# A change to a kernel

A Trainium2 kernel in Tile. Each change is traced through the code before it is run; then its result is given, and at the end why.

## The inputs

From the reference program:

~~~python
D_MODEL = 1024
BATCH = 1
SEQ = 512
DEPTH = 2
D_MIX = D_MODEL
SB_HEAD_DIM = 64
SB_HEADS = (D_MIX // 2) // SB_HEAD_DIM
SB_WIDTH = SB_HEADS * SB_HEAD_DIM
SB_BLOCK = 128
GLA_HEADS = 4
GLA_DV = (D_MIX // 2) // GLA_HEADS
GLA_DK = GLA_DV // 2
GLA_K_WIDTH = GLA_HEADS * GLA_DK
GLA_V_WIDTH = GLA_HEADS * GLA_DV
GLA_RANK = 16
GLA_GATE_NORM = 16.0
GLA_CHUNK = 64
D_IN_PROJ = 3 * SB_WIDTH + 2 * GLA_K_WIDTH + 2 * GLA_V_WIDTH + GLA_RANK
N_GROUPS = 4
EXPERTS_PER_GROUP = 8
TOP_K_IN_GROUP = 2
D_EXPERT = 256
N_MOD = 6
EPS = 1e-6
kernel_name = "hybrid_sb_gla_hmoe_adaln"
_drawn_inputs = setup_inputs
def setup_inputs(seed: int = 0) -> dict:
    key = jax.random.key(seed)
    ks = jax.random.split(key, 20)
    f32 = jnp.float32
    nrm = lambda k, shape, s: jax.random.normal(k, shape, f32) * s
    L, D = DEPTH, D_MODEL
    return {
        "x": nrm(ks[0], (BATCH, SEQ, D), 1.0),
        "c": nrm(ks[1], (BATCH, D), 1.0),
        "w_ada": nrm(ks[2], (L, D, N_MOD * D), 0.5 * D ** -0.5),
        "b_ada": nrm(ks[3], (L, N_MOD * D), 0.02),
        "norm_mix": 1.0 + nrm(ks[4], (L, D), 0.02),
        "norm_ffn": 1.0 + nrm(ks[5], (L, D), 0.02),
        "w_in": nrm(ks[6], (L, D, D_IN_PROJ), D ** -0.5),
        "w_gk2": nrm(ks[7], (L, GLA_RANK, GLA_K_WIDTH), GLA_RANK ** -0.5),
        "b_gk": 2.0 + nrm(ks[8], (L, GLA_K_WIDTH), 0.1),
        "q_gain": 1.0 + nrm(ks[9], (L, SB_HEAD_DIM), 0.02),
        "k_gain": 1.0 + nrm(ks[10], (L, SB_HEAD_DIM), 0.02),
        "gla_gain": 1.0 + nrm(ks[11], (L, GLA_DV), 0.02),
        "w_out": nrm(ks[12], (L, D_MIX, D), D_MIX ** -0.5),
        "w_router_grp": nrm(ks[13], (L, D, N_GROUPS), D ** -0.5),
        "b_router_grp": nrm(ks[14], (L, N_GROUPS), 0.01),
        "w_router_exp": nrm(ks[15], (L, D, N_GROUPS * EXPERTS_PER_GROUP), D ** -0.5),
        "b_router_exp": nrm(ks[16], (L, N_GROUPS * EXPERTS_PER_GROUP), 0.01),
        "w_gate": nrm(ks[17], (L, N_GROUPS, EXPERTS_PER_GROUP, D, D_EXPERT), D ** -0.5),
        "w_up": nrm(ks[18], (L, N_GROUPS, EXPERTS_PER_GROUP, D, D_EXPERT), D ** -0.5),
        "w_down": nrm(ks[19], (L, N_GROUPS, EXPERTS_PER_GROUP, D_EXPERT, D), D_EXPERT ** -0.5),
    }
def setup_inputs(seed=0):
    import zlib
    import numpy as np
    out = dict(_drawn_inputs(seed))
    spreads = {}
    factors = {'norm_mix': 4.057,
     'norm_ffn': 3.149,
     'b_gk': 3.142,
     'q_gain': 8.0,
     'k_gain': 7.466,
     'gla_gain': 7.547,
     'b_router_grp': 5.635,
     'b_router_exp': 4.292}
    for name, (base, spread) in spreads.items():
        noise = np.random.default_rng([zlib.crc32(name.encode()), seed]).standard_normal(out[name].shape)
        drawn = base * np.exp(spread * noise) if base else spread * noise
        out[name] = __import__('jax').numpy.asarray(drawn.astype(out[name].dtype))
    for name, factor in factors.items():
        out[name] = (out[name] * factor).astype(out[name].dtype)
    return out
~~~

## The kernel

This version passes the check below. Parts that the changes do not touch are left out, as marked.

~~~python
import math
from contextlib import ExitStack
import concourse.bass as bass
import concourse.tile as tile
from concourse import mybir
from concourse.bass import ds
from concourse._compat import with_exitstack
F = mybir.dt.float32
R = mybir.dt.float32r
BF = mybir.dt.bfloat16
I32 = mybir.dt.int32
U32 = mybir.dt.uint32
AF = mybir.ActivationFunctionType
OP = mybir.AluOpType
AX = mybir.AxisListType
PSUM = bass.MemoryType.PSUM
D, S, L = 1024, 512, 2
P = 128
NT, KT = S // P, D // P
EPS = 1e-6
SBW, GKW, GVW, RANK, NIN = 512, 256, 512, 16, 3088
NE, FE, CAP = 32, 256, 64
NX = 16
@with_exitstack
def hybrid_decoder_kernel(ctx, tc, x, c, w_ada, b_ada, norm_mix, norm_ffn, w_in, w_gk2, b_gk, q_gain,
# ... lines 26 to 28 left out
    const = ctx.enter_context(tc.tile_pool(name="const", bufs=1))
    tiny = ctx.enter_context(tc.tile_pool(name="tiny", bufs=2))
    dram = ctx.enter_context(tc.tile_pool(name="dram", bufs=1, space=bass.MemoryType.DRAM))
    V, A, G, T, SY = nc.vector, nc.scalar, nc.gpsimd, nc.tensor, nc.sync
    def slots(pool, tag, bufs, size):
        def get(shape, dt=F, name=None):
            n = 2 if dt == BF else 4
            for d in shape[1:]:
                n *= d
            assert n <= size, (tag, shape)
            return pool.tile(shape, dt, name=name or tag, tag=tag, bufs=bufs)
        return get
# ... lines 41 to 44 left out
    def psum_pool(name):
        if psum[0]:
            psum[0].__exit__(None, None, None)
        psum[:] = [tc.tile_pool(name=name, bufs=1, space=PSUM, reuse_waits="tile")]
        psum.append(psum[0].__enter__())
    def bank(name, tag, bufs, shape=None):
        return psum[1].tile(shape or [P, 512], F, name=name, tag=tag, bufs=bufs)
    def acc(name="acc"):
        return bank(name, "acc", 4)
    def att(name="att"):
        return bank(name, "att", 3)
    def misc(name="misc", shape=None):
        return bank(name, "misc", 1, shape)
    def mm(o, a, b, start, stop):
        T.matmul(o, a, b, start=start, stop=stop, skip_group_check=True)
    def pm(o, a, b, start, stop):
        tc.keep_in_program_order(T.matmul(o, a, b, start=start, stop=stop, skip_group_check=True))
    def keep_warm(b, n):
        ps = bank("warm", "y", 2)
        for _ in range(n):
            pm(ps[:, 0:b.shape[-1]], ident, b, True, True)
    def kept_dma(eng, o, a):
        tc.keep_in_program_order(eng.dma_start(o, a))
    def along(src, offset, n):
        return bass.AP(tensor=src.tensor, offset=src.offset + offset, ap=[[0, P], [1, n]])
    def split(src, hi, lo, eng=V):
        A.activation(hi, src, AF.Copy)
        eng.tensor_tensor(lo, src, hi.bitcast(F), op=OP.subtract)
    def rsqrt(o, a, eps, eng=A):
        V.tensor_scalar(a, a, eps, None, op0=OP.add)
        t = tiny.tile(list(o.shape), F, name="newton")
        if eng is A:
            A.activation(t, a, AF.Ln)
            A.activation(o, t, AF.Exp, scale=-0.5)
        else:
            tc.keep_in_program_order(eng.tensor_tensor(o, a, neg_half[:, 0:o.shape[1]], op=OP.pow))
        V.tensor_tensor(t, o, o, op=OP.mult)
        V.scalar_tensor_tensor(t, t, -0.5, a, op0=OP.mult, op1=OP.mult)
        V.scalar_tensor_tensor(o, t, 1.5, o, op0=OP.add, op1=OP.mult)
    def load_x(src, eng):
        xt = []
        v = src.rearrange("(t p) d -> p t d", p=P)
        for i in range(2):
            t = xq([P, 2, D], name="x")
            eng.dma_start(t, v[:, 2 * i:2 * i + 2])
            xt.append(t)
        return xt
    def dump(name, ap):
        if dbg is not None and name in dbg:
            SY.dma_start(dbg[name], ap)
    ints = gts([P, D], I32, name="ints")
    jp_i = ints[:, 0:128]
    G.iota(jp_i, pattern=[[1, P]], base=0, channel_multiplier=-1)
    jp = ints[:, 512:640].bitcast(F)
    V.tensor_copy(jp, jp_i)
    ident = const.tile([P, P], F, name="ident")
    V.tensor_scalar(ident, jp, 0.0, None, op0=OP.is_equal)
    nU = const.tile([P, P], R, name="nU")
    V.tensor_scalar(nU, jp, 0.0, -1.0, op0=OP.is_le, op1=OP.mult)
    n1 = const.tile([P, P], R, name="n1")
    V.tensor_scalar(n1, jp, 0.0, -1.0, op0=OP.mult, op1=OP.add)
    after = const.tile([P, P], F, name="after")
    V.tensor_scalar(after, jp, 0.0, None, op0=OP.is_gt)
    negm = const.tile([P, P], F, name="negm")
    V.tensor_scalar(negm, jp, 0.0, -30000.0, op0=OP.is_le, op1=OP.mult)
    ones = const.tile([P, P], F, name="ones")
    V.memset(ones, 1.0)
    neg_half = const.tile([P, NT], F, name="neg_half")
    V.memset(neg_half, -0.5)
    after_b = const.tile([P, P], BF, name="after_b")
    V.tensor_copy(after_b, after)
    ones_b = const.tile([P, P], BF, name="ones_b")
    V.memset(ones_b, 1.0)
    glam = const.tile([P, P], F, name="glam")
    V.tensor_scalar(glam, jp, 0.0, None, op0=OP.is_ge)
# ... lines 120 to 124 left out
    io_i = ints[:, 128:384]
    G.iota(io_i, pattern=[[1, 256]], base=0, channel_multiplier=0)
    iota = const.tile([P, 256], F, name="iota")
    V.tensor_copy(iota, io_i)
    iota16, iota144 = const.tile([P, 8], F, name="iota16"), const.tile([P, NE], F, name="iota144")
    V.tensor_scalar(iota16, iota[:, 0:8], -16.0, None, op0=OP.add)
    V.tensor_scalar(iota144, iota[:, 0:NE], -144.0, None, op0=OP.add)
    tok_i = ints[:, 407:407 + NT]
    G.iota(tok_i, pattern=[[P, NT]], base=1, channel_multiplier=1)
    tok = const.tile([P, NT], F, name="tok")
    V.tensor_copy(tok, tok_i)
    sid_i = ints[:, 384:400]
    G.iota(sid_i, pattern=[[P, NE // 2]], base=0, channel_multiplier=1)
    sid = const.tile([P, NE // 2], F, name="sid")
    V.tensor_scalar(sid, sid_i, -1.0, None, op0=OP.mult)
    thr_i = ints[:, 400:407]
    G.iota(thr_i, pattern=[[CAP, 7]], base=CAP, channel_multiplier=0)
    thr = const.tile([P, 7], F, name="thr")
    V.tensor_copy(thr, thr_i)
    reset = const.tile([P, 8, 64], BF, name="reset")
    V.memset(reset, 1.0)
    V.memset(reset[:, :, 0:1], 0.0)
    cT = const.tile([P, KT], F, name="cT")
    SY.dma_start(cT, c.rearrange("o (p k) -> p (o k)", k=KT))
    def load_rows():
        rows = rowt[0]([100, P], name="rows")
        for l in range(L):
            for i in range(2):
                r = 32 * l + 16 * i
                kept_dma(SY, rows[r:r + 16], b_ada[l, 3 * D * i:3 * D * i + 2 * D].rearrange("(r p) -> r p", p=P))
        kept_dma(SY, rows[64:80], norm_mix.rearrange("l (k p) -> (l k) p", p=P))
        kept_dma(SY, rows[80:96], norm_ffn.rearrange("l (k p) -> (l k) p", p=P))
        kept_dma(SY, rows[96:100], b_gk.rearrange("l (g p) -> (l g) p", p=P))
        ps = misc("cols")
        T.transpose(ps[:, 0:100], rows, ident[0:100, 0:100])
        V.tensor_copy(cols, ps[:, 0:100])
    def log_exp():
        tc.keep_in_program_order(A.preload_act_table_set("natural_log_exp_and_others"))
    log_exp()
    cs = ints[:, 640:896].bitcast(F).rearrange("p (k m) -> p k m", k=KT)
    ct1 = const.tile([P, KT], F, name="ct1")
    A.activation(ct1, cT, AF.Exp, scale=-1.0)
    A.activation(ct1, ct1, AF.Ln, bias=1.0)
    A.activation(ct1, ct1, AF.Exp, scale=-1.0)
    tc.keep_in_program_order(V.tensor_tensor(ct1, ct1, cT, op=OP.mult))
    V.tensor_copy(cs, ct1[:, :, None].to_broadcast([P, KT, 32]))
    xs = dram.tile([S, D], F, name="xs")
    xg = dram.tile([S, D], F, name="xg")
    mod = [const.tile([P, 6, KT], F, name=f"mod{l}") for l in range(L)]
    gates, gms, rowt = {}, {}, {}
    cols = const.tile([P, 100], F, name="cols")
# ... lines 176 to 178 left out
    halves = {}
    def ada(l, c0, n, raw, bank, at, tails=None):
        vec, half = c0 // D, c0 % D // 512
        src = w_ada[l].rearrange("(p k) n -> p k n", k=KT)
# ... lines 183 to 189 left out
        row = rowt[at]([P, n], name="row")
# ... lines 191 to 221 left out
    def modulation(l, vec, k, ps):
        ffn, scale = vec // 3, vec % 3
        m = mod[l][:, 2 * ffn + 1 - scale, k]
        V.tensor_tensor(m, ps[:, 0:k.stop - k.start], bias_r[:, l, 2 * ffn + scale, k], op=OP.add)
        if scale:
            V.scalar_tensor_tensor(m, m, 1.0, norm_r[:, ffn, l, k], op0=OP.add, op1=OP.mult)
            V.tensor_scalar(m, m, math.sqrt(D), None, op0=OP.mult)
    def tail(l, vec, rows, bank):
        ps = bank("sums")
# ... lines 231 to 233 left out
        v = dram.tile([2, 512], F, name=f"sums{l}{vec}")
        G.dma_start(v, rows[1][0::64])
        yield
        kp = const.tile([KT, P], F, name="kp", tag="kp")
# ... lines 238 to 240 left out
        ps = bank("modT")
# ... lines 242 to 244 left out
    def square(ss, xt, tt, q):
        junk = small([P, 512], BF, name="junk")
        A.activation(junk, xt[tt // 2][:, tt % 2, 512 * q:512 * q + 512], AF.Square, accum_out=ss[:, q, tt:tt + 1])
    def inv_rms(ss, eng=A):
        rs = tiny.tile([P, NT], F, name="rs")
        sm = tiny.tile([P, NT], F, name="sm")
        V.tensor_tensor(sm, ss[:, 0], ss[:, 1], op=OP.add)
        rsqrt(rs, sm, D * EPS, eng)
        return rs
    def mixer(l, xt, ss, x_src, pool, later):
# ... lines 255 to 263 left out
        s2 = slots(pool, "s2", 4, 2048)
# ... lines 265 to 283 left out
        gain = const.tile([P, 2], F, name="gain", tag="gain")
# ... lines 285 to 288 left out
        glag = const.tile([P, P], F, name="glag", tag="glag")
        G.dma_start(glag, along(gla_gain, l * P, P))
        wg2 = const.tile([RANK, GKW], F, name="wg2", tag="wg2")
        G.dma_start(wg2, w_gk2[l])
        lrT = const.tile([RANK, S], F, name="lrT", tag="lrT")
# ... lines 294 to 297 left out
        pin = tiny.tile([P, 1], F, name="pin")
        A.copy(pin, ss[:, 0, 0:1])
        tc.keep_in_program_order(A.preload_act_table_set("natural_log_exp_and_others"))
        rs = inv_rms(ss, G if l else A)
        xn = []
        for tt in range(NT):
# ... lines 304 to 311 left out
        def transposed(k):
            for g in first.get(k, ()):
                for _ in g:
                    pass
            ps = att("hT")
            for tt in range(NT):
                T.transpose(ps[:, P * tt:P * tt + P], xn[tt][:, P * k:P * k + P], ident)
            hf = s2([P, S], name="hf")
            V.tensor_scalar(hf, ps, mod[l][:, 0, k:k + 1], mod[l][:, 1, k:k + 1], op0=OP.mult, op1=OP.add)
            split(hf, hh[k // 4][:, k % 4], hl[k // 4][:, k % 4])
        mixt = {}
        def mixed(i):
            if i // 2 not in mixt:
                if i // 2 == 3:
                    t = htx([P, 2, 2, S], R, name="mixhl")
                    mixt[3] = (t[:, 0], t[:, 1])
                else:
                    mixt[i // 2] = (mixs([P, 2, S], R, name="mixh"), mixs([P, 2, S], R, name="mixl"))
            h, lo = mixt[i // 2]
            return h[:, i % 2], lo[:, i % 2]
# ... lines 332 to 334 left out
        def advance():
            c = chains.pop(0)
            if next(c, "end") != "end":
                chains.append(c)
        def project(cols, n, nb, finish, feature=False, lead=False):
            held, parts, banks = {}, {}, []
            def load(k):
                if k % 2 == 0:
                    if lead and k:
                        for g in first.get(k, ()):
                            next(g)
                    t = raw([P, 2, n], name="raw")
                    at = 0
                    for start, w in cols:
                        SY.dma_start(t[:, :, at:at + w], wv[:, k:k + 2, start:start + w])
                        at += w
                    held[k], held[k + 1] = t[:, 0], t[:, 1]
            def prep(k):
                if lead:
                    transposed(k)
                parts[k] = [whl([P, n], R, name="whl") for _ in range(2)]
                split(held.pop(k), *parts[k], G if k % 3 else V)
# ... lines 357 to 376 left out
        def sb_qk(g):
            def finish(banks):
                qk = sbq[g] = xq([P, NT, 8, 64], name="qk")
                so = tiny.tile([P, NT, 8], F, name="sqk")
                ss = tiny.tile([P, NT, 8], F, name="ssq")
# ... lines 382 to 392 left out
        def sb_v(g):
            n = 256 + RANK * g
            def finish(banks):
# ... lines 396 to 399 left out
                if g:
                    lr = tiny.tile([P, NT, RANK], F, name="lr")
# ... lines 402 to 410 left out
        def sb_attend(g):
# ... lines 412 to 483 left out
            seg = [(0, 2, 0, 0), (1, 1, 128, 128), (2, 0, 256, 256), (3, 0, 384, 128)]
            def values(pr):
                v = sbv[g]
                po = misc("pv")
                for n, (j, u, q0, c0) in enumerate(seg):
                    for i in range(2):
                        hd = 2 * pr + i
                        mm(po[64 * i:64 * i + 64, q0:512], v[:, j, 64 * hd:64 * hd + 64],
                           kept[hd][4][u][:, c0:c0 + 512 - q0], n == 0, n == 3)
                split(po, *mixed(2 * g + pr))
                done.add(2 * g + pr)
# ... lines 495 to 513 left out
        def gla_gates(g, q, k):
# ... lines 515 to 528 left out
            dec = tiny.tile([P, 8], F, name="dec")
# ... lines 530 to 541 left out
        def gla_qk(g):
            def finish(banks):
                q = gl([P, S], name="gq")
                k = gl([P, S], name="gk")
                A.copy(q, banks[0])
                V.tensor_copy(k, banks[1])
                chains.append(gla_gates(g, q, k))
            project([(3 * SBW + P * g, P), (3 * SBW + GKW + P * g, P)], 256, 2, finish, feature=True)
        def gla_vr(g):
            def finish(banks):
                gv = val([P, NT, 2, P], name="gv")
                gr = val([P, NT, 2, P], name="gr")
                for tt in range(NT):
                    A.copy(gv[:, tt].rearrange("p h d -> p (h d)"), banks[tt][:, 0:256])
                    V.tensor_copy(gr[:, tt].rearrange("p h d -> p (h d)"), banks[tt][:, 256:512])
                gvr[g] = (gv, gr)
                chains.append(gla_attend(g))
            project([(3 * SBW + 2 * GKW + 256 * g, 256), (3 * SBW + 2 * GKW + GVW + 256 * g, 256)], 512, NT, finish)
        def gla_attend(g):
# ... lines 561 to 606 left out
            for h in range(2):
# ... lines 608 to 617 left out
                so, ss = tiny.tile([P, NT], F, name="oso"), tiny.tile([P, NT], F, name="oss")
# ... lines 619 to 635 left out
            def load(n):
                if n % 2 == 0:
                    t = raw([P, 2, 512], name="raw")
                    SY.dma_start(t, wo[:, ks[n]:ks[n] + 2, cols])
                    held[n], held[n + 1], held[n, "raw"] = t[:, 0], t[:, 1], t
            def prep(n):
                if not xr:
                    xr.extend(load_x(x_src, G))
                if n % 2 == 0:
                    t = held[n, "raw"]
                    G.tensor_tensor(t, t, gates[l, 2][:, None, cols].to_broadcast([P, 2, 512]), op=OP.mult)
                parts[n] = (whl([P, 512], R, name="wh"), whl([P, 512], R, name="wl"))
                split(held.pop(n), *parts[n], G if n % 2 else V)
            def product(n, tt):
                mh, ml = mixed(ks[n])
                wh, wl = parts[n]
                t = slice(P * tt, P * tt + P)
                for j, (a, m) in enumerate(((mh[:, t], wh), (mh[:, t], wl), (ml[:, t], wh))):
                    mm(banks[tt], a, m, n == 0 and j == 0, n == len(ks) - 1 and j == 2)
            def add(tt):
                xc = xr[tt // 2][:, tt % 2, cols]
                V.tensor_tensor(xc, banks[tt], xc, op=OP.add)
                if ks[-1] == KT - 1:
                    square(ss, xr, tt, cch)
# ... lines 660 to 695 left out
        ss = tiny.tile([P, 2, NT], F, name="ss")
        for i, (weight, _, _, run) in enumerate(steps):
# ... lines 698 to 715 left out
        for _ in later:
            pass
        return xr, ss
    route = {}
    def router_weights(l, s2):
        for i in (2, 3):
            v = dram.tile([D], F, name=f"mod{l}{i}")
            G.dma_start(v.rearrange("(k p) -> p k", p=P), mod[l][:, i])
            G.dma_start(mod[l][:, i + 2], v.rearrange("(p k) -> p k", k=KT))
        wr = const.tile([P, KT, 36], F, name="wr", tag="wr")
        kept_dma(G, wr[:, :, 0:4], w_router_grp[l].rearrange("(k p) n -> p k n", p=P))
        kept_dma(G, wr[:, :, 4:36], w_router_exp[l].rearrange("(k p) n -> p k n", p=P))
        lc = const.tile([P, 36], F, name="lc", tag="lc")
        kept_dma(G, lc[:, 0:4], along(b_router_grp, l * 4, 4))
        kept_dma(G, lc[:, 4:36], along(b_router_exp, l * 32, 32))
        t = s2([P, KT, 36], name="lc")
        V.tensor_tensor(t, wr, mod[l][:, 3, :, None].to_broadcast([P, KT, 36]), op=OP.mult)
        sums = s2([P, 36], name="lcs")
        V.reduce_sum(sums, t.rearrange("p k e -> p e k"), axis=AX.X)
        ps = misc("lc")
        mm(ps[:, 0:36], ones, sums, True, True)
        V.tensor_tensor(lc, ps[:, 0:36], lc, op=OP.add)
        V.tensor_tensor(wr, wr, mod[l][:, 2, :, None].to_broadcast([P, KT, 36]), op=OP.mult)
        route[l] = [wr, lc, None]
    def logits(l, xt, ks, s2):
        wr, lc, lg = route[l]
        if lg is None:
            lg = route[l][2] = misc("lg", [P, NT, 36])
        for k in ks:
            ps = att("xT")
            for tt in range(NT):
                T.transpose(ps[:, P * tt:P * tt + P], xt[tt // 2][:, tt % 2, P * k:P * k + P], ident)
            t = s2([P, S], name="xT")
            (A.copy if k % 2 else V.tensor_copy)(t, ps)
            for tt in range(NT):
                mm(lg[:, tt], t[:, P * tt:P * tt + P], wr[:, k], tt == 0 and k == 0, k == KT - 1)
    def logits_of(l, xt, tt, s2):
        wr, lc, lg = route[l]
        ps = att("xT")
        for k in range(4, KT):
            T.transpose(ps[:, P * (k - 4):P * (k - 3)], xt[tt // 2][:, tt % 2, P * k:P * k + P], ident)
        t = s2([P, S], name="xT")
        (A.copy if tt % 2 else V.tensor_copy)(t, ps)
        for k in range(4, KT):
            mm(lg[:, tt], t[:, P * (k - 4):P * (k - 3)], wr[:, k], False, k == KT - 1)
    def moe(l, xt, ss, pool):
        wgu = slots(pool, "wgu", 5, 16384)
        wd = slots(pool, "wd", 4, 8192)
        g4 = slots(pool, "gT", 3, 4096)
        rows_ = slots(pool, "rows", 4, 4096)
        ot = slots(pool, "o", 2, 2048)
        ohl = slots(pool, "ohl", 4, 2048)
        ohs = slots(pool, "ohT", 1, 2048)
        s2 = slots(pool, "s2", 2, 2048)
        s1 = slots(pool, "s1", 4, 1024)
        queue = [(0, 0), (0, 1), (0, 2), (0, 3), (1, 0), (1, 1), (0, 4), (1, 2), (1, 3)]
        for i in range(0, NE, 2):
            queue += [(0, e) for e in (i + 5, i + 6) if e < NE] + [(1, e) for e in (i + 4, i + 5) if e < NE]
        loaded = {}
        def load_expert(which, src):
            if which:
                t = wd([P, 2048], name="wd")
                SY.dma_start(t, src(w_down).rearrange("(p k) n -> p (k n)", p=P))
            else:
                t = wgu([P, 2, 2048], name="wgu")
                for h, w in enumerate((w_gate, w_up)):
                    SY.dma_start(t[:, h], src(w).rearrange("(p k) n -> p (k n)", p=P))
            return t
        def load_weights(n):
            for _ in range(min(n, len(queue))):
                w, e = queue.pop(0)
                loaded[w, e] = load_expert(w, lambda src: src[l, e // 8, e % 8])
        load_weights(9)
        wr, lc, lg = route.pop(l)
        rs = inv_rms(ss)
        for tt in range(NT):
            xn = rows_([P, KT, P], name="xn")
            A.activation(xn, xt[tt // 2][:, tt % 2].rearrange("t (p k) -> t k p", k=KT), AF.Copy, scale=rs[:, tt:tt + 1])
            kept_dma(G, xg[P * tt:P * tt + P, :], xn.rearrange("t k p -> t (k p)"))
        def t3(n, name, dt=F):
            return pool.tile([P, NT, n], dt, name=name)
        def b3(ap, n):
            return ap.to_broadcast([P, NT, n])
        def ib(n, src=iota):
            return src[:, None, 0:n].to_broadcast([P, NT, n])
        lo = t3(36, "lo")
        for tt in range(NT):
            V.scalar_tensor_tensor(lo[:, tt], lg[:, tt], rs[:, tt:tt + 1], lc, op0=OP.mult, op1=OP.add)
        dump(f"lo{l}", lo)
        psum_pool(f"psum_moe{l}")
        def first_max(v, n, name):
            m, d, oh, ix = t3(1, name + "m"), t3(n, name + "d"), t3(n, name + "oh"), t3(1, name + "ix")
            V.reduce_max(m, v, axis=AX.X)
            V.tensor_tensor(d, v, b3(m, n), op=OP.subtract)
            V.scalar_tensor_tensor(oh, d, 0.0, ib(n, iota16), op0=OP.is_ge, op1=OP.mult)
            V.tensor_reduce(ix, oh, axis=AX.X, op=OP.min)
            if name != "b":
                V.tensor_tensor(oh, ib(n, iota16), b3(ix, n), op=OP.is_equal)
            return m, d, ix, oh
        _, ge, gi, go = first_max(lo[:, :, 0:4], 4, "g")
        pick = pool.tile([P, NT, 8, 4], F, name="pick")
        V.tensor_tensor(pick, lo[:, :, 4:36].rearrange("p t (g e) -> p t e g", g=4),
                        go[:, :, None, :].to_broadcast([P, NT, 8, 4]), op=OP.mult)
        sl = t3(8, "sl")
        V.reduce_sum(sl, pick, axis=AX.X)
        m1, _, i1, o1 = first_max(sl, 8, "a")
        s2nd = t3(8, "s2nd")
        V.scalar_tensor_tensor(s2nd, o1, -3.0e38, sl, op0=OP.mult, op1=OP.add)
        m2, _, i2, _ = first_max(s2nd, 8, "b")
        eid = t3(2, "eid")
        ex = pool.tile([P, NT, 2, NE], F, name="ex")
# ... lines 827 to 829 left out
        both = t3(NE, "both", BF)
        V.tensor_tensor(both, ex[:, :, 0], ex[:, :, 1], op=OP.add)
        exn = ohl([P, NT * 2, NE], name="exn")
# ... lines 833 to 836 left out
        for tt in range(NT + 1):
            for t2 in range(min(tt + 1, NT)):
                pm(rk[:, tt], after_b if t2 == tt else ones_b, both[:, t2], tt == 0, t2 == min(tt, NT - 1))
        keep_warm(lo.rearrange("p t e -> p (t e)"), 6)
        pos = t3(2, "pos")
        tmp = pool.tile([P, NT, 2, NE], F, name="tmp")
        n_e = pool.tile([P, NE], F, name="n_e")
        V.tensor_tensor(tmp, ex, rk[:, 0:NT, None, :].to_broadcast([P, NT, 2, NE]), op=OP.mult)
        V.reduce_sum(pos, tmp, axis=AX.X)
        slot, far = t3(2, "slot"), t3(2, "far")
        V.scalar_tensor_tensor(slot, eid, float(CAP), pos, op0=OP.mult, op1=OP.add)
        V.tensor_scalar(far, pos, float(CAP), 1.0e6, op0=OP.is_ge, op1=OP.mult)
        V.scalar_tensor_tensor(slot, far, 144.0 * CAP, slot, op0=OP.add, op1=OP.add)
        V.tensor_copy(n_e, rk[:, NT])
        dump(f"eid{l}", eid)
        dump(f"slot{l}", slot)
        def numbered(ps, idx):
            none = tiny.tile(list(idx.shape), F, name="none")
            V.tensor_scalar(none, ps, 0.0, 65536.0, op0=OP.is_equal, op1=OP.mult)
            V.scalar_tensor_tensor(idx, ps, -1.0, none, op0=OP.add, op1=OP.add)
        def fetch(idx):
            r = rows_([P, D], name="rows")
            G.indirect_dma_start(r, None, xg[:, :], bass.IndirectOffsetOnAxis(ap=idx, axis=0),
                                 bounds_check=S - 1, oob_is_err=False)
            return r
        def gather(fetched):
            n = P * len(fetched)
            gT = []
            def make():
                for k2 in range(KT // 2):
                    if k2 % 2 == 0:
                        gT.append(g4([P, 4, n], name="gT"))
                    ps = bank("g", "g", 2)
                    for k in (2 * k2, 2 * k2 + 1):
                        if k % 2:
                            yield
                        for j, r in enumerate(fetched):
                            at = n * (k % 2) + P * j
                            tc.keep_in_program_order(T.transpose(ps[:, at:at + P], r[:, P * k:P * k + P], ident))
                    for k in (2 * k2, 2 * k2 + 1):
                        src = ps[:, n * (k % 2):n * (k % 2) + n]
                        m, b = mod[l][:, 4, k:k + 1], mod[l][:, 5, k:k + 1]
                        o = gT[k // 4][:, k % 4]
                        if k % 2:
                            A.activation(o, src, AF.Identity, scale=m, bias=b)
                        else:
                            V.tensor_scalar(o, src, m, b, op0=OP.mult, op1=OP.add)
                    yield
            return gT, make()
        def hidden(gT, c0, ws):
            n = len(ws)
            gu = bank("gu", "gu", 1)
            for k in range(KT):
                for i in range(n):
                    pm(gu[64 * i:64 * i + 64].rearrange("p (h f) -> p h f", h=2),
                       gT[k // 4][:, k % 4, c0 + 64 * i:c0 + 64 * i + 64],
                       ws[i][:, :, 256 * k:256 * k + 256], k == 0, k == KT - 1)
                yield
            r = slice(0, 64 * n)
            hs = s1([P, 256], name="hs")
            if n == 1:
                V.memset(hs[64:128], 0.0)
            A.activation(hs[r], gu[r, 0:256], AF.Silu)
            V.tensor_tensor(hs[r], hs[r], gu[r, 256:512], op=OP.mult)
            yield hs
        def turn(hs):
            ps = misc("hsT")
            for j in range(2):
                tc.keep_in_program_order(T.transpose(ps[:, P * j:P * j + P], hs[:, j::2], ident))
            hT = s1([P, 2, P], name="hT")
            A.copy(hT, ps[:, 0:256].rearrange("p (j s) -> p j s", j=2))
            return hT
        def down(hT, ws, i=None):
            n = len(ws)
            r = slice(0, 64 * n)
            parts, last = [], None
            if i == NE // 2 - 1:
                last = wgu([P, 2, 2, 512], R, name="last")
            for q in range(2):
                pd = bank("d", "d", 2)
                for j in range(2):
                    for e in range(n):
                        pm(pd[64 * e:64 * e + 64], hT[:, j, 64 * e:64 * e + 64],
                           ws[e][:, D * j + 512 * q:D * j + 512 * q + 512], j == 0, j == 1)
                o = ot([P, 512], name="o")
                gate = gates[l, 5][r, 512 * q:512 * q + 512]
                if i is None:
                    V.tensor_tensor(o[r], pd[r], gate, op=OP.mult)
                    parts.append(o)
                else:
                    V.scalar_tensor_tensor(o, pd, cws[:, i:i + 1], gate, op0=OP.mult, op1=OP.mult)
                    if last is not None:
                        hi, lo = last[:, q, 0], last[:, q, 1]
                    else:
                        hi, lo = ohl([P, 512], R, name="ohi"), ohl([P, 512], R, name="olo")
                    A.activation(hi, o, AF.Copy)
                    (G if last is None else V).tensor_tensor(lo, o, hi.bitcast(F), op=OP.subtract)
                    parts.append((hi, lo))
            return parts
        def add(tt, q, ps, last):
            xc = xt[tt // 2][:, tt % 2, 512 * q:512 * q + 512]
            V.tensor_tensor(xc, ps, xc, op=OP.add)
            if last:
                if l < L - 1:
                    square(ss, xt, tt, q)
                else:
                    SY.dma_start(out[0, P * tt:P * tt + P, 512 * q:512 * q + 512], xc)
        def places(i):
            o1 = s2([P, S], name="o1")
            V.tensor_scalar(o1, slots_row[:, 0], sid[:, i:i + 1], None, op0=OP.is_equal)
            oT = (rows_ if i == NE // 2 - 1 else ohs)([P, S], R, name="oT")
            V.scalar_tensor_tensor(oT, slots_row[:, 1], sid[:, i:i + 1], o1, op0=OP.is_equal, op1=OP.add)
            return oT
        units = [(tt, q) for tt in range(NT) for q in range(2)]
        def combine(u, oT, parts):
            tt, q = units[u]
            ps = bank("y", "y", 2)
            for j in range(2):
                pm(ps, oT[:, P * tt:P * tt + P], parts[q][j], j == 0, j == 1)
            add(tt, q, ps, False)
# ... lines 957 to 960 left out
            def unit(n, u):
                tt, q = order[u]
                if n == 0:
                    ps[u] = bank("y", *tags[u])
                oT, parts = pairs[n]
                for j in range(2):
                    pm(ps[u], oT[:, P * tt:P * tt + P], parts[q][j], n == 0 and j == 0, n == 1 and j == 1)
                if n:
                    add(tt, q, ps[u], True)
# ... lines 970 to 974 left out
        def spread(slot, slot0):
            sb = tiny.tile([P, NT, 2], F, name="sb")
# ... lines 977 to 989 left out
        def add_rows(wT, o, n):
            for tt in range(NT):
                for q in range(2):
                    ps = bank("y", "y", 2)
                    mm(ps, wT[0:n, P * tt:P * tt + P], o[q][0:n], True, True)
                    add(tt, q, ps, True)
        over, xcnt = t3(2, "over"), pool.tile([P, 1], I32, name="xcnt")
        xei, xslot = pool.tile([P, NX + 1], I32, name="xei"), pool.tile([P, 1], F, name="xslot")
        def overflow_lists():
            cmp = s2([P, NE, 7], name="cmp")
            V.tensor_tensor(cmp, n_e[:, :, None].to_broadcast([P, NE, 7]), thr[:, None, :].to_broadcast([P, NE, 7]), op=OP.is_gt)
            extra = pool.tile([P, NE], F, name="extra")
            V.reduce_sum(extra, cmp, axis=AX.X)
            upto = pool.tile([P, NE], F, name="upto")
            V.tensor_tensor_scan(upto, ones[:, 0:NE], extra, 0.0, op0=OP.mult, op1=OP.add)
            base = pool.tile([P, NE], F, name="base")
            V.tensor_tensor(base, upto, extra, op=OP.subtract)
            cq = pool.tile([P, NT, 2, 7], F, name="cq")
            V.tensor_tensor(cq, pos[:, :, :, None].to_broadcast([P, NT, 2, 7]),
                            thr[:, None, None, :].to_broadcast([P, NT, 2, 7]), op=OP.is_ge)
            q = t3(2, "q")
            V.reduce_sum(q, cq, axis=AX.X)
            xb = s2([P, NT, 2, NE], name="xb")
            V.tensor_tensor(xb, ex, base[:, None, None, :].to_broadcast([P, NT, 2, NE]), op=OP.mult)
            V.reduce_sum(over, xb, axis=AX.X)
            V.scalar_tensor_tensor(over, over, float(CAP), pos, op0=OP.mult, op1=OP.add)
            V.tensor_scalar(over, over, 1.0 - CAP, None, op0=OP.add)
            V.tensor_scalar(q, q, 0.0, None, op0=OP.is_gt)
            V.tensor_tensor(over, over, q, op=OP.mult)
            V.tensor_scalar(over, over, -1.0, None, op0=OP.add)
            V.tensor_copy(xcnt, upto[:, NE - 1:NE])
            ge_ = s2([P, NX, NE], name="ge_")
            V.tensor_tensor(ge_, iota[:, 0:NX, None].to_broadcast([P, NX, NE]),
                            upto[:, None, :].to_broadcast([P, NX, NE]), op=OP.is_ge)
            xe = pool.tile([P, NX + 1], F, name="xe")
            V.memset(xe, 0.0)
            V.reduce_sum(xe[:, 0:NX], ge_, axis=AX.X)
            V.tensor_scalar(xe, xe, float(NE - 1), None, op0=OP.min)
            V.tensor_copy(xei, xe)
            V.memset(xslot, 0.0)
        ohp = [ohl([P, NT, 2, CAP], name="ohp") for _ in range(2)]
        for h in range(2):
            places_h = pos.rearrange("p t k -> p (t k)")[:, NT * h:NT * h + NT, None, None]
            tc.keep_in_program_order(V.tensor_tensor(ohp[h], iota[:, None, None, 0:CAP].to_broadcast([P, NT, 2, CAP]),
                                                     places_h.to_broadcast([P, NT, 2, CAP]), op=OP.is_equal))
        def by_slot(values, name):
            lst = misc(name, [P, NE])
            for i in range(NT * 2):
                pm(lst, ohp[i // NT][:, i % NT].rearrange("p a s -> p (a s)"), values[:, i], i == 0, i == NT * 2 - 1)
            return lst.rearrange("p (i a) -> p i a", a=2)
        idx = pool.tile([P, NE // 2], I32, name="idx")
        nv = by_slot(exn, "nv")
        for a in range(2):
            numbered(nv[64 * a:64 * a + 64, :, a], idx[64 * a:64 * a + 64])
        keep_warm(lo.rearrange("p t e -> p (t e)"), 14)
        fetched = [fetch(idx[:, i:i + 1]) for i in range(4)]
        gs = t3(1, "gs")
        A.activation(ge, ge, AF.Exp)
        V.reduce_sum(gs, ge, axis=AX.X)
        gw = t3(1, "gw")
        V.reciprocal(gw, gs)
        cw = t3(2, "cw")
        e2 = t3(1, "e2")
        V.tensor_tensor(e2, m2, m1, op=OP.subtract)
        A.activation(e2, e2, AF.Exp)
        tc.keep_in_program_order(A.preload_act_table_set("silu_and_others"))
        den = t3(1, "den")
        V.tensor_scalar(den, e2, 1.0, None, op0=OP.add)
        V.reciprocal(den, den)
        V.tensor_tensor(cw[:, :, 0:1], den, gw, op=OP.mult)
        V.tensor_tensor(e2, e2, den, op=OP.mult)
        V.tensor_tensor(cw[:, :, 1:2], e2, gw, op=OP.mult)
        dump(f"cw{l}", cw)
        exw = tmp.rearrange("p t k e -> p (t k) e")
        V.tensor_tensor(exw, ex.rearrange("p t k e -> p (t k) e"), cw.rearrange("p t k -> p (t k)")[:, :, None].to_broadcast([P, NT * 2, NE]), op=OP.mult)
        cws = pool.tile([P, NE // 2], F, name="cws")
        slots_row = pool.tile([P, 2, S], F, name="slots_row")
        def weights_by_slot():
            lv = by_slot(exw, "lst")
            V.tensor_copy(cws[0:64], lv[0:64, :, 0])
            V.tensor_copy(cws[64:128], lv[64:128, :, 1])
            for k in range(2):
                ps = bank("slots", "y", 2)
                dg = ot([P, NT, P], name="dg")
                V.tensor_tensor(dg, ident[:, None, :].to_broadcast([P, NT, P]),
                                slot[:, :, k:k + 1].to_broadcast([P, NT, P]), op=OP.mult)
                for tt in range(NT):
                    pm(ps[:, P * tt:P * tt + P], n1.bitcast(F), dg[:, tt], tt == 0, True)
                A.copy(slots_row[:, k], ps)
        gT, rest = gather(fetched[0:2])
        for _ in rest:
            pass
        hs = None
        for i in range(NE // 2):
            while not {(0, 2 * i), (0, 2 * i + 1)} <= set(loaded):
                load_weights(1)
            if i % 2 == 0:
                now = gT
                if i < NE // 2 - 2:
                    gT, rest = gather(fetched[i + 2:i + 4])
                    fetched += [fetch(idx[:, j:j + 1]) for j in range(i + 4, min(i + 6, NE // 2))]
            if i:
                part = places(i - 1), down(hT, [loaded.pop((1, e)) for e in (2 * i - 2, 2 * i - 1)], i - 1)
            *_, hs = hidden(now, P * (i % 2), [loaded.pop((0, e)) for e in (2 * i, 2 * i + 1)])
            load_weights(4)
            if i == 1:
                overflow_lists()
            if i == NE // 2 - 1:
                break
            if i == 0:
                weights_by_slot()
            for u in range(4):
                for v in range(2):
                    if i:
                        combine(2 * u + v, *part)
                next(rest, None)
                if u == 2:
                    hT = turn(hs)
        last = []
        end = combine_last([part, last])
        next(end)
        last += places(i), down(turn(hs), [loaded.pop((1, e)) for e in (2 * i, 2 * i + 1)], i)
        n_x = nc.values_load(xcnt[0:1, 0:1], min_val=0, max_val=NX)
        for _ in end:
            pass
        with tc.For_i(0, n_x, 1):
            ei = nc.values_load(xei[0:1, 0:1], engines=[mybir.EngineType.SP], min_val=0, max_val=NE - 1)
            def one(src):
                return src[l].rearrange("g e a b -> (g e) a b")[ds(ei, 1)].rearrange("e a b -> (e a) b")
            wx = [load_expert(w, one) for w in range(2)]
            nx = misc("nx", [P, 1])
            sb = tiny.tile([P, NT, 2], F, name="sb")
# ... lines 1122 to 1128 left out
            ix = tiny.tile([P, 1], I32, name="ix")
# ... lines 1130 to 1136 left out
            sh1 = tiny.tile([P, NX], I32, name="sh1")
# ... lines 1138 to 1142 left out
    xt, ss = None, tiny.tile([P, 2, NT], F, name="ss")
    for l in range(L):
        if l:
            psum_pool(f"psum_mixer{l}")
        with tc.tile_pool(name=f"mixer{l}", bufs=1, reuse_waits="tile") as pool:
            raw = slots(pool, "raw", 4, 4096)
            def later(s2, l=l, raw=raw):
                tails, left = [], 2
                for ll, j in [(l, j) for j in range(4, 12)] + [(l + 1, j) for j in range(4) if l + 1 < L]:
                    for _ in ada(ll, 512 * j, 512, raw, misc, l, tails):
                        yield
                        if tails and next(tails[0], "end") == "end":
                            tails.pop(0)
                            left -= 1
                            if left == 0:
                                router_weights(l, s2)
                for t in tails:
                    yield from t
# ... lines 1161 to 1164 left out
        with tc.tile_pool(name=f"moe{l}", bufs=1, reuse_waits="tile") as pool:
# ... lines 1166 to 1169 left out
_INS = ['x', 'c', 'w_ada', 'b_ada', 'norm_mix', 'norm_ffn', 'w_in', 'w_gk2', 'b_gk', 'q_gain', 'k_gain', 'gla_gain',
        'w_out', 'w_router_grp', 'b_router_grp', 'w_router_exp', 'b_router_exp', 'w_gate', 'w_up', 'w_down']
_OUTS = [((1, S, D), 'float32')]
def kernel(**inputs):
# ... lines 1174 to 1180 left out
    for name in _INS:
        a = _np.ascontiguousarray(inputs[name])
        arrays[f"in_{name}_dram"] = a
        args.append(nc.dram_tensor(f"in_{name}_dram", a.shape, _mybir.dt.from_np(a.dtype), kind="ExternalInput").ap())
    for i, (shape, dtype) in enumerate(_OUTS):
        dt = _mybir.dt.from_np(_np.dtype(dtype))
        args.append(nc.dram_tensor(f"out_{i}_dram", shape, dt, kind="ExternalOutput").ap())
# ... lines 1188 to 1192 left out
~~~

## The check

Each version is built for the chip and then run in the instruction-level simulator with its race detector on. The run must end, and the outputs must be finite and agree with the reference within bounds. A version can fail by a data race, a semaphore race, a deadlock, NaN or inf, wrong values, a read of memory that it has not written, or a refusal by the build. The simulator fills memory that was never written with NaN and refuses most reads of bytes that still belong to an earlier tile. Tile gives a tile its slot at its first write; tiles of one tag take their slots in the order in which the code first writes them, while other ready work may be reordered; a deadlock over slots is found when the kernel is built. The race detector takes semaphore waits and drains, with what follows from them, as order. Queue order serves between TensorE's matmuls and transposes, except in the row-tile case below; on another engine it does not order a compute instruction's write after an earlier compute instruction's read, whatever the distance. It also counts as data races, when nothing orders them, two engines on one PSUM bank and 32-partition quadrant, reads included; two matmuls from different row tiles of one tiling mode into one bank and quadrant; and two Pool instructions in which different Q7 cores both read or both write the same 16 partitions, the cores being counted from each operand's start partition. A wait on an engine's compute instruction covers its earlier compute instructions. Most reads of SBUF or PSUM bytes last written under another tensor's name are refused, padding included.

## Change 1, to the kernel above

~~~diff
--- before.py
+++ after.py
@@ -99,6 +99,8 @@
     V.tensor_copy(jp, jp_i)
     ident = const.tile([P, P], F, name="ident")
     V.tensor_scalar(ident, jp, 0.0, None, op0=OP.is_equal)
+    two_parts = const.tile([P, 36], F, name="two_parts")
+    V.tensor_tensor(two_parts, ident[:, 0:36], ident[:, 64:100], op=OP.add)
     nU = const.tile([P, P], R, name="nU")
     V.tensor_scalar(nU, jp, 0.0, -1.0, op0=OP.is_le, op1=OP.mult)
     n1 = const.tile([P, P], R, name="n1")
@@ -130,7 +132,7 @@
     V.tensor_scalar(iota16, iota[:, 0:8], -16.0, None, op0=OP.add)
     V.tensor_scalar(iota144, iota[:, 0:NE], -144.0, None, op0=OP.add)
     tok_i = ints[:, 407:407 + NT]
-    G.iota(tok_i, pattern=[[P, NT]], base=1, channel_multiplier=1)
+    G.iota(tok_i, pattern=[[P, NT]], base=1 - 65536, channel_multiplier=1)
     tok = const.tile([P, NT], F, name="tok")
     V.tensor_copy(tok, tok_i)
     sid_i = ints[:, 384:400]
@@ -740,15 +742,15 @@
     def logits(l, xt, ks, s2):
         wr, lc, lg = route[l]
         if lg is None:
-            lg = route[l][2] = misc("lg", [P, NT, 36])
+            lg = route[l][2] = [misc("lgT"), None]
         for k in ks:
             ps = att("xT")
             for tt in range(NT):
                 T.transpose(ps[:, P * tt:P * tt + P], xt[tt // 2][:, tt % 2, P * k:P * k + P], ident)
             t = s2([P, S], name="xT")
             (A.copy if k % 2 else V.tensor_copy)(t, ps)
-            for tt in range(NT):
-                mm(lg[:, tt], t[:, P * tt:P * tt + P], wr[:, k], tt == 0 and k == 0, k == KT - 1)
+            o = 64 * (k % 2)
+            mm(lg[0][o:o + 36], wr[:, k], t, k < 2, False)
     def logits_of(l, xt, tt, s2):
         wr, lc, lg = route[l]
         ps = att("xT")
@@ -756,8 +758,18 @@
             T.transpose(ps[:, P * (k - 4):P * (k - 3)], xt[tt // 2][:, tt % 2, P * k:P * k + P], ident)
         t = s2([P, S], name="xT")
         (A.copy if tt % 2 else V.tensor_copy)(t, ps)
+        c = slice(P * tt, P * tt + P)
         for k in range(4, KT):
-            mm(lg[:, tt], t[:, P * (k - 4):P * (k - 3)], wr[:, k], False, k == KT - 1)
+            o = 64 * (k % 2)
+            mm(lg[0][o:o + 36, c], wr[:, k], t[:, P * (k - 4):P * (k - 3)], False, k >= KT - 2)
+        t = s2([P, P], name="lgT")
+        G.memset(t, 0.0)
+        if lg[1] is None:
+            lg[1] = att("lg")[:, 0:NT * 36].rearrange("p (t e) -> p t e", t=NT)
+        for i, copy in enumerate((V.tensor_copy, A.copy)):
+            r = slice(64 * i, 64 * i + 36)
+            copy(t[r], lg[0][r, c])
+        mm(lg[1][:, tt], t, two_parts, tt == 0, True)
     def moe(l, xt, ss, pool):
         wgu = slots(pool, "wgu", 5, 16384)
         wd = slots(pool, "wd", 4, 8192)
@@ -786,7 +798,7 @@
                 w, e = queue.pop(0)
                 loaded[w, e] = load_expert(w, lambda src: src[l, e // 8, e % 8])
         load_weights(9)
-        wr, lc, lg = route.pop(l)
+        wr, lc, (_, lg) = route.pop(l)
         rs = inv_rms(ss)
         for tt in range(NT):
             xn = rows_([P, KT, P], name="xn")
@@ -799,8 +811,8 @@
         def ib(n, src=iota):
             return src[:, None, 0:n].to_broadcast([P, NT, n])
         lo = t3(36, "lo")
-        for tt in range(NT):
-            V.scalar_tensor_tensor(lo[:, tt], lg[:, tt], rs[:, tt:tt + 1], lc, op0=OP.mult, op1=OP.add)
+        V.tensor_tensor(lo, lg, rs[:, :, None].to_broadcast([P, NT, 36]), op=OP.mult)
+        V.tensor_tensor(lo, lo, lc[:, None, :].to_broadcast([P, NT, 36]), op=OP.add)
         dump(f"lo{l}", lo)
         psum_pool(f"psum_moe{l}")
         def first_max(v, n, name):
@@ -851,9 +863,7 @@
         dump(f"eid{l}", eid)
         dump(f"slot{l}", slot)
         def numbered(ps, idx):
-            none = tiny.tile(list(idx.shape), F, name="none")
-            V.tensor_scalar(none, ps, 0.0, 65536.0, op0=OP.is_equal, op1=OP.mult)
-            V.scalar_tensor_tensor(idx, ps, -1.0, none, op0=OP.add, op1=OP.add)
+            return V.tensor_scalar(idx, ps, 65535.0, None, op0=OP.add)
         def fetch(idx):
             r = rows_([P, D], name="rows")
             G.indirect_dma_start(r, None, xg[:, :], bass.IndirectOffsetOnAxis(ap=idx, axis=0),
@@ -863,18 +873,19 @@
             n = P * len(fetched)
             gT = []
             def make():
-                for k2 in range(KT // 2):
-                    if k2 % 2 == 0:
+                nk = 512 // n
+                for k0 in range(0, KT, nk):
+                    if k0 % 4 == 0:
                         gT.append(g4([P, 4, n], name="gT"))
                     ps = bank("g", "g", 2)
-                    for k in (2 * k2, 2 * k2 + 1):
+                    for k in range(k0, k0 + nk):
                         if k % 2:
                             yield
                         for j, r in enumerate(fetched):
-                            at = n * (k % 2) + P * j
+                            at = n * (k - k0) + P * j
                             tc.keep_in_program_order(T.transpose(ps[:, at:at + P], r[:, P * k:P * k + P], ident))
-                    for k in (2 * k2, 2 * k2 + 1):
-                        src = ps[:, n * (k % 2):n * (k % 2) + n]
+                    for k in range(k0, k0 + nk):
+                        src = ps[:, n * (k - k0):n * (k - k0) + n]
                         m, b = mod[l][:, 4, k:k + 1], mod[l][:, 5, k:k + 1]
                         o = gT[k // 4][:, k % 4]
                         if k % 2:
@@ -1027,47 +1038,45 @@
             V.tensor_scalar(xe, xe, float(NE - 1), None, op0=OP.min)
             V.tensor_copy(xei, xe)
             V.memset(xslot, 0.0)
-        ohp = [ohl([P, NT, 2, CAP], name="ohp") for _ in range(2)]
-        for h in range(2):
-            places_h = pos.rearrange("p t k -> p (t k)")[:, NT * h:NT * h + NT, None, None]
-            tc.keep_in_program_order(V.tensor_tensor(ohp[h], iota[:, None, None, 0:CAP].to_broadcast([P, NT, 2, CAP]),
-                                                     places_h.to_broadcast([P, NT, 2, CAP]), op=OP.is_equal))
+        ohp = ohl([P, NT * 2, CAP], name="ohp")
+        tc.keep_in_program_order(V.tensor_tensor(ohp, iota[:, None, 0:CAP].to_broadcast([P, NT * 2, CAP]),
+                                                 pos.rearrange("p t k -> p (t k)")[:, :, None].to_broadcast([P, NT * 2, CAP]),
+                                                 op=OP.is_equal))
         def by_slot(values, name):
-            lst = misc(name, [P, NE])
+            lst = misc(name, [P, NE // 2])
             for i in range(NT * 2):
-                pm(lst, ohp[i // NT][:, i % NT].rearrange("p a s -> p (a s)"), values[:, i], i == 0, i == NT * 2 - 1)
-            return lst.rearrange("p (i a) -> p i a", a=2)
+                for a in range(2):
+                    pm(lst[64 * a:64 * a + 64], ohp[:, i], values[:, i, a::2], i == 0, i == NT * 2 - 1)
+            return lst
         idx = pool.tile([P, NE // 2], I32, name="idx")
-        nv = by_slot(exn, "nv")
-        for a in range(2):
-            numbered(nv[64 * a:64 * a + 64, :, a], idx[64 * a:64 * a + 64])
-        keep_warm(lo.rearrange("p t e -> p (t e)"), 14)
+        listed = numbered(by_slot(exn, "nv"), idx)
+        keep_warm(lo.rearrange("p t e -> p (t e)"), 20)
         fetched = [fetch(idx[:, i:i + 1]) for i in range(4)]
-        gs = t3(1, "gs")
-        A.activation(ge, ge, AF.Exp)
-        V.reduce_sum(gs, ge, axis=AX.X)
-        gw = t3(1, "gw")
-        V.reciprocal(gw, gs)
-        cw = t3(2, "cw")
-        e2 = t3(1, "e2")
-        V.tensor_tensor(e2, m2, m1, op=OP.subtract)
-        A.activation(e2, e2, AF.Exp)
-        tc.keep_in_program_order(A.preload_act_table_set("silu_and_others"))
-        den = t3(1, "den")
-        V.tensor_scalar(den, e2, 1.0, None, op0=OP.add)
-        V.reciprocal(den, den)
-        V.tensor_tensor(cw[:, :, 0:1], den, gw, op=OP.mult)
-        V.tensor_tensor(e2, e2, den, op=OP.mult)
-        V.tensor_tensor(cw[:, :, 1:2], e2, gw, op=OP.mult)
-        dump(f"cw{l}", cw)
-        exw = tmp.rearrange("p t k e -> p (t k) e")
-        V.tensor_tensor(exw, ex.rearrange("p t k e -> p (t k) e"), cw.rearrange("p t k -> p (t k)")[:, :, None].to_broadcast([P, NT * 2, NE]), op=OP.mult)
+        with tc.issue_after(listed.ins):
+            gs = t3(1, "gs")
+            A.activation(ge, ge, AF.Exp)
+            V.reduce_sum(gs, ge, axis=AX.X)
+            gw = t3(1, "gw")
+            V.reciprocal(gw, gs)
+            cw = t3(2, "cw")
+            e2 = t3(1, "e2")
+            V.tensor_tensor(e2, m2, m1, op=OP.subtract)
+            A.activation(e2, e2, AF.Exp)
+            tc.keep_in_program_order(A.preload_act_table_set("silu_and_others"))
+            den = t3(1, "den")
+            V.tensor_scalar(den, e2, 1.0, None, op0=OP.add)
+            V.reciprocal(den, den)
+            V.tensor_tensor(cw[:, :, 0:1], den, gw, op=OP.mult)
+            V.tensor_tensor(e2, e2, den, op=OP.mult)
+            V.tensor_tensor(cw[:, :, 1:2], e2, gw, op=OP.mult)
+            dump(f"cw{l}", cw)
+            exw = tmp.rearrange("p t k e -> p (t k) e")
+            V.tensor_tensor(exw, ex.rearrange("p t k e -> p (t k) e"), cw.rearrange("p t k -> p (t k)")[:, :, None].to_broadcast([P, NT * 2, NE]), op=OP.mult)
         cws = pool.tile([P, NE // 2], F, name="cws")
         slots_row = pool.tile([P, 2, S], F, name="slots_row")
         def weights_by_slot():
             lv = by_slot(exw, "lst")
-            V.tensor_copy(cws[0:64], lv[0:64, :, 0])
-            V.tensor_copy(cws[64:128], lv[64:128, :, 1])
+            V.tensor_copy(cws, lv)
             for k in range(2):
                 ps = bank("slots", "y", 2)
                 dg = ot([P, NT, P], name="dg")
@@ -1076,9 +1085,10 @@
                 for tt in range(NT):
                     pm(ps[:, P * tt:P * tt + P], n1.bitcast(F), dg[:, tt], tt == 0, True)
                 A.copy(slots_row[:, k], ps)
-        gT, rest = gather(fetched[0:2])
+        gT, rest = gather(fetched[0:1])
         for _ in rest:
             pass
+        gT1, second = gather(fetched[1:2])
         hs = None
         for i in range(NE // 2):
             while not {(0, 2 * i), (0, 2 * i + 1)} <= set(loaded):
@@ -1090,13 +1100,15 @@
                     fetched += [fetch(idx[:, j:j + 1]) for j in range(i + 4, min(i + 6, NE // 2))]
             if i:
                 part = places(i - 1), down(hT, [loaded.pop((1, e)) for e in (2 * i - 2, 2 * i - 1)], i - 1)
-            *_, hs = hidden(now, P * (i % 2), [loaded.pop((0, e)) for e in (2 * i, 2 * i + 1)])
+            *_, hs = hidden(gT1 if i == 1 else now, 0 if i < 2 else P * (i % 2), [loaded.pop((0, e)) for e in (2 * i, 2 * i + 1)])
             load_weights(4)
             if i == 1:
                 overflow_lists()
             if i == NE // 2 - 1:
                 break
             if i == 0:
+                for _ in second:
+                    pass
                 weights_by_slot()
             for u in range(4):
                 for v in range(2):
~~~

### Trace

1. Hunks in order.
- `two_parts` [P,36], from two slices of `ident`.
- `tok_i` base becomes 1−65536.
- `logits`: output transposed into `misc("lgT")` [P,512], partitions 0:36 (even k) and 64:100 (odd k).
- `logits_of`: the same per tt; new `s2` tile "lgT", `G.memset`, new `att("lg")` bank, copies on V and A, a matmul with `two_parts`.
- `route.pop` unpacks `lg[1]`.
- `lo`: two V ops in place of four.
- `numbered`: a single add of 65535.
- `gather`: `nk = 512 // n` k-values per "g" bank.
- `ohp` becomes one tile; `by_slot` writes [P,16] in two halves; the weight block goes under `issue_after`.
- `cws`: one copy.
- The first gather is split into two of n=128; a third "gT" set `gT1`.

2. `two_parts[p,e]` is 1 at p=e and at p=64+e. Both inputs start at partition 0, and V wrote `ident` just before, a tracked dependency.

3. `numbered`. Token index j gives `tok` = j+1−65536. Adding 65535 returns j, and an empty slot (0) gives 65535, above `bounds_check=S - 1`. Before: tok−1 = j, empty 65535. The same values, all exact in fp32. The lines that build `exn` and the overflow index (833-836, 1122-1130) are left out.

4. Written-bits of the "lgT" bank. `logits_of` covers k=4..7, so `logits` covers k=0..3. k=0 has start, writes 36 partitions from 0, and clears quadrants 0-1. k=1 has start at partition 64 and clears quadrants 2-3. The Trainium skill, "PSUM — Partial Sum Buffer", states that a first matmul clears the bank only on the quadrants it writes, so k=1 leaves k=0's bits alone. k=2,3 add over 512 columns; k=4..7 add into columns `c`. All operands start at partition 0 with K=128, one row tile. The sums are right.

5. The new `s2` tile. Are unwritten rows fed to the matmul? `G.memset(t, 0.0)` writes all 128 partitions, then the copies fill 0:36 and 64:100. Rows 36:64 and 100:128 are zero against zero rows of `two_parts`. 512 bytes fit 2048. GpSimd touches SBUF only.

6. V and A on one bank. `V.tensor_copy` reads partitions 0:36 (quadrants 0-1), `A.copy` reads 64:100 (quadrants 2-3): different quadrants. TensorE writes for tt+1 land in the same quadrants at columns 128:256. Tile serializes same-bank pairs of two engines within one tensor, and `lg[0]` is one tensor, so these are ordered. Only written partitions are read.

7. `mm(lg[1][:, tt], t, two_parts, tt == 0, True)`: out[token,e] = t[e,token] + t[64+e,token], shape [128,36]. tt=0 clears all four quadrants; tt=1..3 write columns 36:72, 72:108, 108:144 where bits are clear, so they overwrite.

8. Slots of "att" (3) and "misc" (1). `lg[1]` holds one "att" slot from the end of tt=0 until the two V ops in `moe`. Sequence: xT(0), lg, xT(1), xT(2), xT(3). Each xT is released after its copy, so two slots rotate. If the output-projection `banks` are "acc", nothing else holds "att"; those lines (660-715) are left out. "misc" is now released earlier than before, at the last copy. `lo` reads `lg` before `psum_pool(f"psum_moe{l}")`, with one PSUM input only, which is legal.

9. `gather` with n=128: nk=4, k0=0,4. Columns `at` = 0,128,256,384 fill one bank of 512. `gT` gets two tiles [P,4,128], 2048 bytes. With n=256: nk=2, k0=0,2,4,6, new `gT` at 0 and 4, two yields per k0, as before. V (even k) and A (odd k) both read the "g" bank; it is one tensor, so the tracker of step 6 orders them.

10. Slots of "gT": `g4 = slots(pool, "gT", 3, 4096)`. Program order of first writes:
- before the loop: G0a, G0b (fetched[0]), both drained.
- i=0: `gather(fetched[2:4])` is only created; `hidden(now, 0, …)` reads G0a, G0b.
- `for _ in second`: G1a takes the third slot; G1b needs one, and G0a is free once hidden(0) has done k=0..3, earlier in order.
- four `next(rest)` at i=0. First: creates G2a, transposes k=0, yields. Second: k=1, writes G2a[0:2]. Third: k=2. Fourth: k=3, writes G2a[2:4]. G2a takes the slot of G0b. Live: G1a, G1b, G2a, which is 3.
- i=1: `hidden(gT1, 0, …)` reads G1a, G1b, freeing both; then `next(rest)` writes G2b. Live: G2a, G2b.
- i=2: hidden(2) reads G2 columns 0:128; G3a takes the third slot; i=3 reads columns 128:256, then G3b. The old pattern.
No write waits on a later reader. `gT1` is an empty list at creation, but `second` is drained at i=0 before `hidden` uses it.

11. Slots of "rows" (4). Four `xn` pass through, then fetched[0..3]. At i=0 fetches 4 and 5 need the slots of 0 and 1. Fetch 5 is written in the code before `second` reads fetched[1]. Does that close a cycle? The transposes of `second` need fetched[1], a "g" bank, and G1 slots, which hang on hidden(0) and weights issued on SY. None depends on GpSimd work behind fetch 5; the first `G.tensor_tensor` in `down` comes at i=1. Fetch 5 waits and is then released.

12. `by_slot`. `ohp` is 8×64×4 = 2048 bytes, the limit of "ohl" exactly, so the assert holds; one slot fewer is used. Each matmul has `ohp[:, i]` [128,64] and `values[:, i, a::2]` [128,16], writing partitions 64a:64a+64, columns 0:16. At i=0, a=0 clears quadrants 0-1 and a=1 clears quadrants 2-3, independent groups. lst[64a+s, j] is slot s of expert 2j+a, equal to the old `nv[64a:64a+64, j, a]`. The step of 2 lies inside the row. All 128×16 elements are written, so `numbered` and `V.tensor_copy(cws, lv)` read written data.

13. `issue_after(listed.ins)` adds edges from V instructions of the block to `numbered`. Could `numbered` depend on them? It depends on `exn`, `ohp`, `pos`. `exw` overwrites `tmp` after `reduce_sum(pos, tmp)`. No reverse edge exists. `keep_warm` at 20 writes 144 columns of a "y" bank that nothing reads.

14. Weighing. No fault follows from the printed lines. The open points are the left-out users of `tok` and of "att". The riskiest new accesses are the V and A copies out of the "lgT" bank, closed by `r = slice(64 * i, 64 * i + 36)` and the bank tracker, and G1b/G2a in three slots, closed by hidden(0) preceding `for _ in second`. The forecast is a pass.

Verdict before the run: it passes the check (chance of passing: 76 in 100).

### Result

The version passed the check. It also gave the right result on a Trainium2 chip.

## Why change 1 passed

A near version failed with a data race:

~~~text
PsumBankConflict: PSUM bank conflict (core 0): PE WRITE(lg_3357) and the earlier PE WRITE(lg_3357) both use PSUM bank 1, partitions 0-31, and nothing orders them: the earlier instruction is PE instruction #1461 and engine PE is only synchronized with PE instructions through #1460. PSUM collision: two Tensor Engine matmuls from different row tiles (stationary operands at SBUF partitions 0 and 64, tiling mode 64x128) write the same PSUM bank quadrant (partitions 0-127 and 0-127) without ordering. The PE array runs different row tiles of one tiling mode concurrently; on trn2 this is NRT error 1004 (PSUM_COLLISION) at 4 or more fp32 columns per matmul and silently wrong sums at 1-2 columns.
[cut]
~~~

From that version to this one:

~~~diff
--- before.py
+++ after.py
@@ -100,4 +100,6 @@
     ident = const.tile([P, P], F, name="ident")
     V.tensor_scalar(ident, jp, 0.0, None, op0=OP.is_equal)
+    two_parts = const.tile([P, 36], F, name="two_parts")
+    V.tensor_tensor(two_parts, ident[:, 0:36], ident[:, 64:100], op=OP.add)
     nU = const.tile([P, P], R, name="nU")
     V.tensor_scalar(nU, jp, 0.0, -1.0, op0=OP.is_le, op1=OP.mult)
@@ -762,4 +764,5 @@
             mm(lg[0][o:o + 36, c], wr[:, k], t[:, P * (k - 4):P * (k - 3)], False, k >= KT - 2)
         t = s2([P, P], name="lgT")
+        G.memset(t, 0.0)
         if lg[1] is None:
             lg[1] = att("lg")[:, 0:NT * 36].rearrange("p (t e) -> p t e", t=NT)
@@ -767,7 +770,5 @@
             r = slice(64 * i, 64 * i + 36)
             copy(t[r], lg[0][r, c])
-        for i in range(2):
-            r = slice(64 * i, 64 * i + 36)
-            mm(lg[1][:, tt], t[r], ident[r, r], tt == 0 and i == 0, i == 1)
+        mm(lg[1][:, tt], t, two_parts, tt == 0, True)
     def moe(l, xt, ss, pool):
         wgu = slots(pool, "wgu", 5, 16384)
~~~

The weakest place is the fold of the two partial logit blocks in `logits_of`, held at partitions 0:36 and 64:100 of the SBUF tile "lgT". The near version folded them with two matmuls, `mm(lg[1][:, tt], t[r], ident[r, r], …)` for i = 0, 1. Their stationary operands `t[r]` start at partitions 0 and 64, and both write the same `lg[1][:, tt]`, 128 partitions by 36 columns. The message names this: "stationary operands at SBUF partitions 0 and 64, tiling mode 64x128", both writing `lg_3357` in bank 1.

The rule comes from the message and agrees with the Trainium skill, "PSUM — Partial Sum Buffer": matmuls from different row tiles of one tiling mode must not write one bank and quadrant unsynchronized, and at 4 or more fp32 columns error 1004 is raised. The width here is 36; the near version on a chip: not run.

`mm(lg[1][:, tt], t, two_parts, tt == 0, True)` closes it: one matmul, all 128 partitions from 0, so no second row tile exists. `two_parts` is 1 at p = e and p = 64+e, which adds the two blocks. `G.memset(t, 0.0)` defines rows 36:64 and 100:128 that this matmul now reads; omitting it: not run. The halved writes in `logits` and `by_slot` take their operands from partition 0, one row tile, and land in separate quadrants.

The trace in hindsight. The forecast was right. Steps 5 and 7 decided it: one full-partition matmul over a zeroed tile. The row-tile rule was applied only in step 4, to the "lgT" bank; step 7 checked bits and shape without naming it, and step 14 ranked other accesses riskier.



Steps 3 and 8 rested on left-out lines (`exn`, the output-projection `banks`), step 4 inferred k=0..3. The simulator pass and the chip result settle these, and the build the slot doubts of steps 10 and 11.

To carry over. When partial results at different SBUF partitions are summed by matmuls into one PSUM output, check the start partition of each stationary operand: slices at 0 and 64 in one tiling mode are different row tiles, which queue order does not separate. If one 128-partition matmul does the sum, check that every partition it reads was written.
